# A change to a kernel

A Trainium2 kernel in raw Bass for eight cores. Each change is traced through the code before it is run; then its result is given, and at the end why.

## The inputs

From the reference program:

~~~python
D_MODEL = 2048
BATCH = 4
SEQ = 4096
DEPTH = 1
HEAD_DIM = 128
D_ATTN = D_MODEL // 2
N_ATTN_HEADS = D_ATTN // HEAD_DIM
D_GMLP = D_MODEL - D_ATTN
N_GMLP_HEADS = D_GMLP // HEAD_DIM
D_MIX = D_ATTN + D_GMLP
CHUNK = 128
Q_BLOCK = 128
D_FF = 4 * D_MODEL
EPS = 1e-6
def setup_inputs(seed: int = 0) -> dict:
    key = jax.random.key(seed)
    ks = jax.random.split(key, 20)
    L = DEPTH
    nrm = jax.random.normal
    x = nrm(ks[0], (BATCH, SEQ, D_MODEL), jnp.float32)
    norm_mix_g = 1.0 + 0.02 * nrm(ks[1], (L, D_MODEL), jnp.float32)
    w_qkv = nrm(ks[2], (L, D_MODEL, 3 * D_ATTN), jnp.float32) * D_MODEL ** -0.5
    w_f = nrm(ks[3], (L, D_MODEL, N_ATTN_HEADS), jnp.float32) * 0.1 * D_MODEL ** -0.5
    w_g = nrm(ks[4], (L, D_MODEL, 2 * D_GMLP), jnp.float32) * D_MODEL ** -0.5
    w_in = jnp.concatenate([w_qkv, w_f, w_g], axis=-1)
    b_f = jax.random.uniform(ks[5], (L, N_ATTN_HEADS), jnp.float32, 1.0, 5.0)
    gmlp_ln_g = 1.0 + 0.02 * nrm(ks[6], (L, D_GMLP), jnp.float32)
    gmlp_ln_b = 0.02 * nrm(ks[7], (L, D_GMLP), jnp.float32)
    w_s = nrm(ks[8], (L, N_GMLP_HEADS, CHUNK, CHUNK), jnp.float32) * CHUNK ** -0.5
    b_s = 1.0 + 0.1 * nrm(ks[9], (L, N_GMLP_HEADS, CHUNK), jnp.float32)
    attn_out_g = 1.0 + 0.02 * nrm(ks[10], (L, D_ATTN), jnp.float32)
    gmlp_out_g = 1.0 + 0.02 * nrm(ks[11], (L, D_GMLP), jnp.float32)
    w_out = nrm(ks[12], (L, D_MIX, D_MODEL), jnp.float32) * D_MIX ** -0.5
    norm_ffn_g = 1.0 + 0.02 * nrm(ks[13], (L, D_MODEL), jnp.float32)
    w_ff1 = nrm(ks[14], (L, D_MODEL, D_FF), jnp.float32) * D_MODEL ** -0.5
    w_ff2 = nrm(ks[15], (L, D_FF, D_MODEL), jnp.float32) * D_FF ** -0.5
    norm_final_g = 1.0 + 0.02 * nrm(ks[16], (D_MODEL,), jnp.float32)
    return {"x": x, "norm_mix_g": norm_mix_g, "w_in": w_in, "b_f": b_f,
            "gmlp_ln_g": gmlp_ln_g, "gmlp_ln_b": gmlp_ln_b, "w_s": w_s, "b_s": b_s,
            "attn_out_g": attn_out_g, "gmlp_out_g": gmlp_out_g, "w_out": w_out,
            "norm_ffn_g": norm_ffn_g, "w_ff1": w_ff1, "w_ff2": w_ff2,
            "norm_final_g": norm_final_g}
~~~

## The kernel

This version passes the check below. Parts that the changes do not touch are left out, as marked.

~~~python
import contextlib
import numpy as np
import concourse.bass as bass
import concourse.mybir as mybir
from concourse.bass_utils import run_bass_kernel_spmd
F32 = mybir.dt.float32
BF16 = mybir.dt.bfloat16
U8 = mybir.dt.uint8
I32 = mybir.dt.int32
AF = mybir.ActivationFunctionType
ALU = mybir.AluOpType
BIG = 30000.0
EPS = 1e-6
GELU = AF.Gelu_apprx_tanh
DM = 2048
NH = 8
DFF = 8192
NCH = 4
KC = DM // 128
DA = NH * 128
EC = 2 * NH
NOWN = NCH * 512
# ... lines 23 to 26 left out
NDG = DM // 512
NFG = DFF // 2048
# ... lines 29 to 32 left out
class Arena:
# ... lines 34 to 38 left out
        self.off = 0
        self.n = 0
    def alloc(self, name, shape, dtype):
        nb = (4 if dtype == F32 else 2) * int(np.prod(shape[1:]))
        off = (self.off + 31) // 32 * 32
        assert off + nb <= self.size, "SBUF arena overflow at %s: %d + %d > %d" % (name, off, nb, self.size)
        self.n += 1
        t = self.nc.alloc_sbuf_tensor_at("%s_%d" % (name, self.n), list(shape), dtype, offset=self.base + off)
        self.off = off + nb
        return t
class Chain:
    def __init__(self, e, sem):
        self.e, self.sem, self.n = e, sem, 0
    def did(self, ins):
        ins.then_inc(self.sem, 1)
        self.n += 1
    def settle(self):
        self.e.wait_ge(self.sem, self.n)
def build():
    nc = bass.Bass("TRN2", target_bir_lowering=False)
    def din(name, shape):
        return nc.dram_tensor(name, list(shape), F32, kind="ExternalInput").ap()
    x_own = din("x_own", [NOWN, DM])
# ... lines 62 to 69 left out
    gfin_d = din("gfin", [1, DM])
# ... lines 71 to 77 left out
    out_d = nc.dram_tensor("out", [NOWN, DM], F32, kind="ExternalOutput").ap()
    def dscr(name, shape):
        return nc.dram_tensor(name, list(shape), BF16, kind="Internal").ap()
# ... lines 81 to 83 left out
    MTs = dscr("MTs", [EC, 128, NOWN])
# ... lines 85 to 90 left out
    pieces = {}
    def mk_piece(name, src):
        pieces[name] = (dscr("wb_" + name, [128, 16, 512]), src.rearrange("(c p) n -> p c n", p=128))
    out_names = ["out%d" % d for d in range(NDG)]
    cast_order = list(out_names)
    for dg in range(NDG):
        mk_piece(out_names[dg], w_out[:, dg * 512:(dg + 1) * 512])
    for fg in range(NFG):
        for fq in range(4):
            c0 = fg * 2048 + fq * 512
            mk_piece("ff1_%d_%d" % (fg, fq), w_ff1[:, c0:c0 + 512])
            cast_order.append("ff1_%d_%d" % (fg, fq))
        for dg in range(NDG):
            mk_piece("ff2_%d_%d" % (fg, dg), w_ff2[fg * 2048:(fg + 1) * 2048, dg * 512:(dg + 1) * 512])
# ... lines 105 to 128 stand in the diff
    ones_f = A.alloc("ones_f", [128, 128], F32)
    ones_b = A.alloc("ones_b", [128, 128], BF16)
    tri_f = A.alloc("tri_f", [128, 128], F32)
    tri_b = A.alloc("tri_b", [128, 128], BF16)
    par = A.alloc("par", [128, 4], F32)
    g1col = A.alloc("g1col", [128, KC], F32)
    g2col = A.alloc("g2col", [128, KC], F32)
# ... lines 136 to 144 left out
    RR = A.alloc("RR", [128, 2, NOWN // 128], F32)
# ... lines 146 to 149 left out
    W = [A.alloc("W%d" % i, [128, KC, 512], BF16) for i in range(4)]
# ... lines 151 to 155 left out
    A.off = vst_off
# ... lines 157 to 160 left out
    A.off = ut_off
    wsTf = A.alloc("wsTf", [128, NH, 128], F32)
    A.off = ut_end
# ... lines 164 to 171 left out
    A.off = x_off
# ... lines 173 to 179 left out
    A.off = mark
# ... lines 181 to 188 left out
    gates_end = A.off
# ... lines 190 to 192 left out
    Dm = A.alloc("Dm", [128, 3, NOWN // 128, 128], BF16)
    Fqb = [A.alloc("Fqb%d" % i, [128, NOWN], F32) for i in range(2)]
    NSB = 4
    Tb = [A.alloc("Tb%d" % i, [128, 512], F32) for i in range(NSB)]
    Pb = [A.alloc("Pb%d" % i, [128, 512], BF16) for i in range(NSB)]
    Lc = [A.alloc("Lc%d" % i, [128, 512], F32) for i in range(2)]
# ... lines 199 to 213 stand in the diff
    ost = [A.alloc("ost%d" % i, [128, DM], F32) for i in range(2)]
    assert A.off <= end_off
    A.off = end_off
    rj_off = A.off
    junk2 = A.alloc("junk2", [128, DM], BF16)
# ... lines 219 to 224 stand in the diff
    PS_T, PS_R, PS_F, PS_SQ = (0, 1), (2, 3, 4, 5), 6, 0
    use_no = {}
    use_by = []
    use_cnt = []
    n_by = {"D": 0, "A": 0}
    def then_use(kind, t, pi, b):
        by = "D" if kind in "kq" else "A"
        n_by[by] += 1
        use_no[kind, t, pi, b] = len(use_by)
        use_by.append(by)
        use_cnt.append(n_by[by])
# ... lines 236 to 274 left out
    for qi in range(NCH):
        unit_end.append(8 * (qi + 1) + (unit_end[-1] if unit_end else 0))
    n_head = NI // NH
    masks_to = []
    for it in items:
        masks_to.append((masks_to[-1] if masks_to else 0) + (it[6] is not None))
    NU = NH * NCH
    def geom(it):
        h, qi, n, nkb, s, masked, dg = it
        c0 = 0 if dg is None else dg * 128
        return c0, 512 - c0, qi * 512 + c0
    with contextlib.ExitStack() as es:
        def sem(name):
            return es.enter_context(nc.semaphore(name))
# ... lines 289 to 295 stand in the diff
        s_hb = [[sem("head%d_%s" % (i, k)) for k in ("k", "v", "q")] for i in range(2)]
        s_ast = [sem("ast_out%d" % i) for i in range(2)]
        s_gfin, s_mT = sem("gfin"), sem("mT")
        s_x1 = [sem("x1_%d" % i) for i in range(2)]
        s_out = [sem("out%d" % i) for i in range(2)]
        s_pool0, s_cst = sem("pool_consts"), sem("dve_consts")
        s_mm, s_f, s_tr = sem("group_done"), sem("f_done"), sem("transposed")
        s_mix, s_ssq = sem("mixed"), sem("ssq_done")
        s_evD, s_evA, s_fe, s_hT = sem("emptied_dve"), sem("emptied_act"), sem("f_emptied"), sem("hT_ready")
        s_sq, s_xn, s_dv = sem("x_squared"), sem("x_normed"), sem("dve_chain")
        s_vln, s_t1, s_gm, s_sqb, s_mw, s_ssqe = sem("vln"), sem("t1"), sem("gm"), sem("gm_squared"), sem("mst_written"), sem("ssq_emptied")
        s_lfe, s_lfl, s_cum, s_FH = sem("gate_exp"), sem("gate_log"), sem("gate_cum"), sem("FH_ready")
        s_S, s_T, s_P, s_M, s_PV = sem("S"), sem("T"), sem("P"), sem("P_masked"), sem("PV")
        s_Dm, s_fqp, s_Fqb = sem("Dm"), sem("Fq_psum"), sem("Fqb")
        s_lnl = sem("ln_sums")
        s_lc, s_an, s_asq, s_astw, s_ssqa, s_ssqd = sem("Lc"), sem("an"), sem("asq"), sem("ast"), sem("ssqa"), sem("ssqa_added")
        s_RR = sem("RR")
        s_op, s_ope = sem("outproj"), sem("outproj_added")
        s_f1, s_relu, s_aT = sem("ff1"), sem("relu"), sem("aT")
        s_f2, s_f2e = sem("ff2"), sem("ff2_added")
        s_h2s, s_h2n, s_tr2, s_h2T = sem("x1_squared"), sem("x1_normed"), sem("x1_transposed"), sem("h2T")
        s_fs, s_fo = sem("final_squared"), sem("final_out")
        block = es.enter_context(nc.Block())
        s_done = {"op": s_op, "f1": s_f1, "f2": s_f2}
# ... lines 320 to 332 left out
        def attention_over(e):
            e.wait_ge(s_PV, NI)
            e.wait_ge(s_P, NI)
            e.wait_ge(s_lc, NU)
            e.wait_ge(s_ssqd, NU)
            e.wait_ge(s_RR, 1)
            e.wait_ge(s_ast[0], 16 * (NU // 2))
            e.wait_ge(s_ast[1], 16 * (NU // 2))
        @block.sync
        def _(e):
            for dst, src in ((par[:, 0:1], par_d[:]), (g1col[:], g1col_d[:]), (g2col[:], g2col_d[:]), (gacol[:], gacol_d[:]),
                             (ggcol[:], ggcol_d[:]), (bfb[:], bf_d[0:1, :].partition_broadcast(128)), (wsTf[:], wsT_d[:])):
                e.dma_start(out=dst, in_=src).then_inc(s_const, 16)
            for n in range(4 * NT):
                tt, b = ORDER[n // 4], n % 4
                src, r0 = (x_own, tt * 512) if tt < NCH else (x_ext, (tt - NCH) * 512)
                if n >= 2:
                    e.wait_ge(s_xn, n - 1)
                e.dma_start(out=xin[n % 2][:], in_=src[r0 + b * 128:r0 + (b + 1) * 128, :]).then_inc(s_x[n % 2], 16)
            e.wait_ge(s_xn, 4 * NT)
            e.wait_ge(s_tr, 8 * NT)
# ... lines 354 to 368 stand in the diff
                i = h % 2
                if h >= 2:
                    e.wait_ge(s_PV, (h - 1) * n_head)
# ... lines 372 to 398 stand in the diff
        @block.tensor
# ... lines 400 to 409 stand in the diff
            def x_transpose(oi, b, half):
                n = 8 * oi + 2 * b + half
                e.wait_ge(s_xn, 4 * oi + b + 1)
                if n >= 2:
                    e.wait_ge(s_hT, n - 1)
                for c in range(8):
                    k = half * 8 + c
                    ins = e.transpose(out=psb(PS_T[half])[:, c * 128:(c + 1) * 128], in_=xnb[b][:, k * 128:(k + 1) * 128], identity=ident_b[:])
                ins.then_inc(s_tr, 1)
            def by_feature(kind, t, pi, j, hTt):
# ... lines 420 to 423 left out
                for c in range(KC):
                    ins = e.matmul(ps[PS_R[n % 4]][:], lhsT=W[w_slot[name]][:, c, j * 128:(j + 1) * 128], rhs=hTt[:, c, :], start=(c == 0), stop=(c == KC - 1))
                ins.then_inc(s_mm, 1)
            def by_token(kind, t, pi, b, hTt):
# ... lines 428 to 431 left out
                for c in range(KC):
                    ins = e.matmul(ps[PS_R[n % 4]][:], lhsT=hTt[:, c, b * 128:(b + 1) * 128], rhs=W[w_slot[name]][:, c, :], start=(c == 0), stop=(c == KC - 1))
                ins.then_inc(s_mm, 1)
            def mix(g):
                e.wait_ge(s_vln, g + 1)
                for hh in range(2):
# ... lines 438 to 440 left out
                    for j in range(4):
                        h = hh * 4 + j
                        ins = e.matmul(ps[bank][:, j * 128:(j + 1) * 128], lhsT=vln[g % 2][:, h * 128:(h + 1) * 128], rhs=wsT[:, h, :], start=True, stop=True)
                    ins.then_inc(s_mix, 1)
            def gm_squares(g):
                e.wait_ge(s_sqb, 2 * g + 2)
                for h in range(NH):
                    ins = e.matmul(ps[PS_SQ][:, g:g + 1], lhsT=sqb[:, g % 2, h, :], rhs=ones_b[:, 0:1], start=(h == 0), stop=(h == NH - 1))
                ins.then_inc(s_ssq, 1)
# ... lines 450 to 452 left out
            for oi in range(NT):
# ... lines 454 to 465 left out
                for b in range(4):
                    for c in range(KC):
                        ins = e.matmul(ps[PS_F][:, b * NH:(b + 1) * NH], lhsT=hTt[:, c, b * 128:(b + 1) * 128], rhs=Wf[:, c, :],
                                       start=(c == 0), stop=(c == KC - 1))
                ins.then_inc(s_f, 1)
# ... lines 471 to 494 left out
            e.matmul(ps[0][:, 0:NBLK * NH], lhsT=tri_f[:], rhs=LF[:].rearrange("p s h -> p (s h)"), start=True, stop=True).then_inc(s_cum, 1)
            e.matmul(ps[1][:, 0:NBLK * NH], lhsT=ones_f[:], rhs=LF[:].rearrange("p s h -> p (s h)"), start=True, stop=True).then_inc(s_cum, 1)
            def Fq_chunk(h, qc, bank):
# ... lines 498 to 500 left out
                for x in range(3):
                    ins = e.matmul(ps[bank][:], lhsT=ones_b[:], rhs=Dm[:, x, qc * 4:(qc + 1) * 4, :].rearrange("p b t -> p (b t)"),
                                   start=(x == 0), stop=(x == 2))
                ins.then_inc(s_fqp, 1)
            def S(g):
                h, qi, n, nkb, s, masked, dg = items[g]
# ... lines 507 to 514 left out
            def attn_squares(u):
                e.wait_ge(s_asq, u + 1)
                la = PS_O[u % 2][1]
                for b in range(4):
                    ins = e.matmul(ps[la][:, b:b + 1], lhsT=asq[u % 2][:, b * 128:(b + 1) * 128], rhs=ones_b[:, 0:1], start=True, stop=True)
                ins.then_inc(s_ssqa, 1)
# ... lines 521 to 525 left out
            for g, (h, qi, n, nkb, s, masked, dg) in enumerate(items):
# ... lines 527 to 546 left out
                if dg is not None:
# ... lines 548 to 551 left out
                e.matmul(ps[oa][:, c0:c0 + N], lhsT=Vh[h % 2][:, s, :], rhs=pb[:, 0:N], start=(n == 0), stop=(n == nkb - 1))
                e.matmul(ps[la][:, c0:c0 + N], lhsT=ones_b[:], rhs=pb[:, 0:N], start=(n == 0), stop=(n == nkb - 1)).then_inc(s_PV, 1)
            attn_squares(NU - 1)
            def outproj(tt):
                e.wait_ge(s_mT, 16 * (tt + 1))
                if tt == 0:
# ... lines 558 to 586 stand in the diff
                    e.wait_ge(s_ope, 16 * (tt + 1))
                for fq in range(4):
                    slot = piece()
                    for j in range(4):
                        n = (tt * NFG + fg) * 16 + fq * 4 + j
                        if n >= 4:
                            e.wait_ge(s_relu, n - 3)
                        for c in range(KC):
                            ins = e.matmul(ps[n % 4][:], lhsT=slot[:, c, j * 128:(j + 1) * 128], rhs=h2T[:, c, :], start=(c == 0), stop=(c == KC - 1))
# ... lines 596 to 612 stand in the diff
                    if fg + 1 < NFG:
                        ff1(tt, fg + 1)
# ... lines 615 to 622 stand in the diff
                n = 4 * oi + b
                e.wait_ge(s_x[n % 2], 16 * (n // 2 + 1))
                if n >= 1:
                    e.wait_ge(s_sq, n)
                e.activation(out=junk[:], in_=xin[n % 2][:], func=AF.Square, accum_out=st4[:, b:b + 1]).then_inc(s_sq, 1)
            n_kst = [0]
# ... lines 629 to 633 left out
            def from_bank(kind, t, pi, b, out, func):
                n = use_no[kind, t, pi, b]
                e.wait_ge(s_mm, n + 1)
                e.activation(out=out, in_=ps[PS_R[n % 4]][:], func=func).then_inc(s_evA, 1)
            def gm_square(g):
                if g >= 2:
                    e.wait_ge(s_ssq, g - 1)
                for hh in range(2):
                    e.wait_ge(s_gm, 2 * g + hh + 1)
                    e.activation(out=sqb[:, g % 2, hh * 4:(hh + 1) * 4, :], in_=t1[hh][:], func=AF.Square).then_inc(s_sqb, 1)
# ... lines 644 to 666 left out
            def gm_store(t):
                e.wait_ge(s_mw, 8 * (t + 1))
                e.dma_start(out=MTs[NH:2 * NH, :, t * 512:(t + 1) * 512].rearrange("h p t -> p h t"), in_=mst[:]).then_inc(s_mst, 16)
# ... lines 670 to 694 left out
            def Fq_copy(h, qc, bank):
                e.wait_ge(s_fqp, NQC * h + qc + 1)
                e.activation(out=Fqb[h % 2][:, qc * 512:(qc + 1) * 512], in_=ps[bank][:], func=AF.Copy).then_inc(s_Fqb, 1)
            def unit_sums(u):
# ... lines 699 to 701 left out
                e.activation(out=Lc[u % 2][:], in_=ps[PS_O[u % 2][1]][:], func=AF.Ln).then_inc(s_lnl, 1)
# ... lines 703 to 714 left out
                e.activation(out=Pb[g % NSB][:, 0:N], in_=Tb[g % NSB][:, 0:N], func=AF.Exp, bias=bias, scale=1.0).then_inc(s_P, 1)
                if u >= 1 and n == 1:
                    unit_sums(u - 1)
                if qi == 1 and 4 <= n < 4 + NQC and h + 1 < NH:
                    Fq_copy(h + 1, n - 4, PS_O[(u + 1) % 2][1])
            unit_sums(NU - 1)
# ... lines 721 to 727 stand in the diff
                        e.wait_ge(s_fs, 4 * (tt - 1))
                    if b >= 1:
                        e.wait_ge(s_h2s, 4 * tt + b)
                    e.activation(out=junk2[:], in_=x1b[tt % 2][:, b, :], func=AF.Square, accum_out=st8[:, b:b + 1]).then_inc(s_h2s, 1)
            def relu(tt, fg):
                if fg == 0:
                    e.wait_ge(s_h2s, 4 * (tt + 1))
# ... lines 735 to 763 stand in the diff
            def rsqrt(dst, src, n, last):
                ta, tb = rsA[:, 0:n], rsB[:, 0:n]
                own.did(e.tensor_single_scalar(out=ta.bitcast(I32), in_=src.bitcast(I32), scalar=1, op=ALU.arith_shift_right))
                own.settle()
                own.did(e.tensor_scalar(out=dst.bitcast(I32), in0=ta.bitcast(I32), scalar1=-1.0, scalar2=float(0x5f3759df), op0=ALU.mult, op1=ALU.add))
                own.settle()
                for i in range(3):
                    own.did(e.tensor_tensor(out=tb, in0=dst, in1=dst, op=ALU.mult))
                    own.settle()
                    own.did(e.tensor_tensor(out=tb, in0=tb, in1=src, op=ALU.mult))
                    own.settle()
                    own.did(e.tensor_scalar(out=tb, in0=tb, scalar1=-0.5, scalar2=1.5, op0=ALU.mult, op1=ALU.add))
                    own.settle()
                    ins = e.tensor_tensor(out=dst, in0=dst, in1=tb, op=ALU.mult)
                    if i == 2 and last is not None:
                        ins.then_inc(last, 1)
                    else:
                        own.did(ins)
                        own.settle()
            def x_norm(oi, b):
# ... lines 784 to 790 left out
                e.tensor_scalar(out=xnb[b][:], in0=xin[n % 2][:], scalar1=st4[:, 4 + b:5 + b], scalar2=None, op0=ALU.mult).then_inc(s_xn, 1)
            def hT_from_psum(oi):
                for b in range(4):
                    for half in range(2):
                        e.wait_ge(s_tr, 8 * oi + 2 * b + half + 1)
                        e.tensor_tensor(out=hT[oi % 4][:, half * 8:half * 8 + 8, b * 128:(b + 1) * 128],
                                        in0=psb(PS_T[half])[:, 0:1024].rearrange("p (c t) -> p c t", c=8),
                                        in1=g1col[:, half * 8:half * 8 + 8].unsqueeze(2).to_broadcast([128, 8, 128]), op=ALU.mult).then_inc(s_hT, 1)
            n_kst = [0]
            def to_kst(kind, t, pi, j):
# ... lines 801 to 806 left out
                e.tensor_copy(out=kst[k % 2][:, j, :], in_=ps[PS_R[n % 4]][:]).then_inc(s_evD, 1)
            e.wait_ge(s_pool0, 4)
            e.tensor_copy(out=ident_b[:], in_=ident_f[:]).then_inc(s_cst, 1)
# ... lines 810 to 813 left out
            e.tensor_scalar(out=par[:, 1:2], in0=par[:, 0:1], scalar1=-1.0, scalar2=1.0, op0=ALU.mult, op1=ALU.add).then_inc(s_cst, 1)
            e.tensor_scalar(out=par[:, 2:3], in0=par[:, 0:1], scalar1=-1.0, scalar2=BIG, op0=ALU.add, op1=ALU.mult).then_inc(s_cst, 1)
            e.tensor_tensor(out=wsT[:], in0=wsTf[:], in1=tri_f[:].unsqueeze(1).to_broadcast([128, NH, 128]), op=ALU.mult).then_inc(s_cst, 1)
# ... lines 817 to 820 left out
            for oi, tt in enumerate(ORDER):
# ... lines 822 to 829 left out
                e.tensor_tensor(out=LF[:, tt * 4:(tt + 1) * 4, :], in0=ps[PS_F][:, 0:4 * NH].rearrange("p (b h) -> p b h", b=4),
                                in1=bfb[:].unsqueeze(1).to_broadcast([128, 4, NH]), op=ALU.add).then_inc(s_fe, 1)
# ... lines 832 to 925 left out
            def T(g):
                h, qi, n, nkb, s, masked, dg = items[g]
# ... lines 928 to 933 left out
                e.scalar_tensor_tensor(out=Tb[g % NSB][:, 0:N], in0=ps[PS_S[g % NSB]][:, 0:N], scalar=SCALE, in1=Fqb[h % 2][:, q0:q0 + N],
                                       op0=ALU.mult, op1=ALU.add).then_inc(s_T, 1)
            def unit_out(u):
# ... lines 937 to 940 left out
                e.tensor_tensor(out=an[u % 2][:], in0=ps[oa][:], in1=Lc[u % 2][:], op=ALU.mult).then_inc(s_an, 1)
# ... lines 942 to 945 left out
                e.tensor_tensor(out=SSQ[:, 0, qi * 4:(qi + 1) * 4], in0=SSQ[:, 0, qi * 4:(qi + 1) * 4], in1=ps[la][:, 0:4], op=ALU.add).then_inc(s_ssqd, 1)
            T(0)
            T(1)
            for g, (h, qi, n, nkb, s, masked, dg) in enumerate(items):
# ... lines 950 to 952 left out
                if dg is not None:
                    e.wait_ge(s_P, g + 1)
                    pb = Pb[g % NSB]
                    e.tensor_tensor(out=pb[:, 0:128], in0=pb[:, 0:128], in1=tri_b[:], op=ALU.mult).then_inc(s_M, 1)
# ... lines 957 to 960 left out
            e.wait_ge(s_ssqe, 1)
            own.did(e.tensor_scalar(out=RR0[:], in0=SSQ[:], scalar1=1.0 / DA, scalar2=EPS, op0=ALU.mult, op1=ALU.add))
            own.settle()
            rsqrt(RR[:].rearrange("p a b -> p (a b)"), RR0[:].rearrange("p a b -> p (a b)"), 2 * (NOWN // 128), s_RR)
            attention_over(e)
# ... lines 966 to 998 stand in the diff
                        e.wait_ge(s_out[i], 16 * 2 * tt)
                if fg >= 2:
# ... lines 1001 to 1032 stand in the diff
                    if fg + 1 < NFG:
# ... lines 1034 to 1044 stand in the diff
            own.did(e.memset(ones_f[:], 1.0))
            own.did(e.memset(ident_f[:], 1.0))
            own.settle()
            own.did(e.affine_select(out=ident_f[:], in_=ident_f[:], pattern=[[-1, 128]], compare_op=ALU.is_equal, fill=0.0, base=0, channel_multiplier=1))
            own.did(e.affine_select(out=tri_f[:], in_=ones_f[:], pattern=[[1, 128]], compare_op=ALU.is_ge, fill=0.0, base=0, channel_multiplier=-1))
            def load_w(name):
# ... lines 1051 to 1054 left out
            def cast(count, after, every):
                for i in range(count):
# ... lines 1057 to 1059 left out
                    e.dma_start(out=pieces[name][0][:], in_=pieces[name][1]).then_inc(s_cast[name], 16)
# ... lines 1061 to 1073 left out
            def gate_diagonals(h):
                if h >= 1:
                    e.wait_ge(s_fqp, NQC * h)
                for x in range(3):
                    e.tensor_tensor(out=Dm[:, x], in0=ident_b[:].unsqueeze(1).to_broadcast([128, NOWN // 128, 128]),
                                    in1=FH[:, x, :, h:h + 1].to_broadcast([128, NOWN // 128, 128]), op=ALU.mult).then_inc(s_Dm, 1)
            def unit_store(u):
# ... lines 1081 to 1085 left out
                e.tensor_tensor(out=asq[u % 2][:], in0=an[u % 2][:], in1=an[u % 2][:], op=ALU.mult).then_inc(s_asq, 1)
                e.tensor_scalar(out=ast[u % 2][:], in0=an[u % 2][:], scalar1=gacol[:, h:h + 1], scalar2=1.0, op0=ALU.mult, op1=ALU.mult).then_inc(s_astw, 1)
                e.wait_ge(s_astw, u + 1)
                e.dma_start(out=MTs[h, :, qi * 512:(qi + 1) * 512], in_=ast[u % 2][:]).then_inc(s_ast[u % 2], 16)
# ... lines 1090 to 1139 left out
~~~

## The check

Each version is built for the chip and then run in the instruction-level simulator with its race detector on. The run must end, and the outputs must be finite and agree with the reference within bounds. A version can fail by a data race, a semaphore race, a deadlock, NaN or inf, wrong values, a read of memory that it has not written, or a refusal by the build. The simulator fills memory that was never written with NaN and refuses most reads of bytes that still belong to an earlier tile.

## Change 1, to the kernel above

~~~diff
--- before.py
+++ after.py
@@ -105,24 +105,40 @@
             cast_order.append("ff2_%d_%d" % (fg, dg))
     ring_order = []
     done = {"op": 0, "f1": 0, "f2": 0}
-    def then_piece(name, by, groups):
-        done[by] += groups
-        ring_order.append((name, by, done[by]))
-    def out_pieces():
-        for name in out_names:
-            then_piece(name, "op", 4)
-    out_pieces()
+    n_slot = [0] * 5
+    n_ring = [0]
+    def then_piece(name, by, upto, slot=None):
+        if slot is None:
+            slot = n_ring[0] % 3
+            n_ring[0] += 1
+        n_slot[slot] += 1
+        ring_order.append((name, slot, n_slot[slot], by, upto))
+    def pieces_in_turn(names, by):
+        for name in names:
+            done[by] += 4
+            then_piece(name, by, done[by])
+    def pieces_at_once(names, by, at, slot):
+        for i, name in enumerate(names):
+            then_piece(name, by, done[by] + 13 + i, slot if i == at else None)
+        done[by] += 16
+    pieces_at_once(out_names, "op", 3, 3)
     for tt in range(NCH):
-        for fq in range(4):
-            then_piece("ff1_0_%d" % fq, "f1", 4)
+        pieces_in_turn(["ff1_0_%d" % fq for fq in range(4)], "f1")
         for fg in range(NFG):
             if fg + 1 < NFG:
-                for fq in range(4):
-                    then_piece("ff1_%d_%d" % (fg + 1, fq), "f1", 4)
+                pieces_in_turn(["ff1_%d_%d" % (fg + 1, fq) for fq in range(4)], "f1")
             if fg == NFG - 1 and tt + 1 < NCH:
-                out_pieces()
-            for dg in range(NDG):
-                then_piece("ff2_%d_%d" % (fg, dg), "f2", 4)
+                pieces_in_turn(out_names, "op")
+            if fg == NFG - 1 and tt == NCH - 1:
+                pieces_at_once(["ff2_%d_%d" % (fg, dg) for dg in range(NDG)], "f2", 2, 4)
+            else:
+                pieces_in_turn(["ff2_%d_%d" % (fg, dg) for dg in range(NDG)], "f2")
+    def out_stage(tt, b):
+        return (ost_last if tt == NCH - 1 else ost)[b % 2]
+    def by_block(at_once):
+        return [(dg, b) for b in range(4) for dg in range(NDG)] if at_once else [(dg, b) for dg in range(NDG) for b in range(4)]
+    op_order = [by_block(tt == 0) for tt in range(NCH)]
+    f2_order = [[by_block(tt == NCH - 1 and fg == NFG - 1) for fg in range(NFG)] for tt in range(NCH)]
     A = Arena(nc, 207 * 1024)
     ident_f = A.alloc("ident_f", [128, 128], F32)
     ident_b = A.alloc("ident_b", [128, 128], BF16)
@@ -199,15 +215,19 @@
     an = [A.alloc("an%d" % i, [128, 512], F32) for i in range(2)]
     asq = [A.alloc("asq%d" % i, [128, 512], BF16) for i in range(2)]
     ast = [A.alloc("ast%d" % i, [128, 512], BF16) for i in range(2)]
+    attn_end = A.off
     A.off = mark
-    wring = [A.alloc("wring%d" % i, [128, 16, 512], BF16) for i in range(3)]
-    gfin_b = A.alloc("gfin_b", [128, DM], F32)
+    x1_1_off = A.off
+    wring3 = A.alloc("wring3", [128, 16, 512], BF16)
+    A.off = x1_1_off
+    x1_1 = A.alloc("x1_1", [128, 4, DM], F32)
+    h2T = A.alloc("h2T", [128, KC, 512], BF16)
     mT = A.alloc("mT", [128, EC, 512], BF16)
-    x1b = [A.alloc("x1_%d" % i, [128, 4, DM], F32) for i in range(2)]
-    h2T = A.alloc("h2T", [128, KC, 512], BF16)
     at_off = A.off
     aT = [A.alloc("aT%d" % i, [128, 16, 512], BF16) for i in range(2)]
     end_off = A.off
+    A.off = at_off
+    ost_last = [A.alloc("ost_last%d" % i, [128, DM], F32) for i in range(2)]
     A.off = at_off
     xnb2 = [A.alloc("xnb2_%d" % i, [128, DM], BF16) for i in range(4)]
     A.off = at_off + 16 * 512 * 2
@@ -219,6 +239,14 @@
     A.off = rj_off
     rtmp = [A.alloc("rtmp%d" % i, [128, 512], F32) for i in range(2)]
     st8 = A.alloc("st8", [128, 16], F32)
+    assert A.off >= attn_end
+    x1_0_off = A.off
+    wring4 = A.alloc("wring4", [128, 16, 512], BF16)
+    A.off = x1_0_off
+    x1_0 = A.alloc("x1_0", [128, 4, DM], F32)
+    x1b = [x1_0, x1_1]
+    gfin_b = A.alloc("gfin_b", [128, DM], F32)
+    wring = [A.alloc("wring%d" % i, [128, 16, 512], BF16) for i in range(3)] + [wring3, wring4]
     ps = [nc.alloc_psum_tensor("ps%d" % i, [128, 512], F32) for i in range(8)]
     def psb(i):
         return ps[i][:].bitcast(BF16)
@@ -289,7 +317,7 @@
         s_cast = {name: sem("cast_" + name) for name in cast_order}
         s_const, s_gconst = sem("consts"), sem("gmlp_consts")
         s_w = {name: sem("w_" + name) for name in list(w_slot) + ["f"]}
-        s_ring = [sem("ring%d" % i) for i in range(3)]
+        s_ring = [sem("ring%d" % i) for i in range(5)]
         s_x = [sem("xin%d" % i) for i in range(2)]
         s_kst = [sem("kst%d" % i) for i in range(2)]
         s_vst, s_mst = sem("vst"), sem("mst")
@@ -354,15 +382,19 @@
             for dst, src in ((lng_b[:], lng_d[0:1, :].partition_broadcast(128)), (lnb_b[:], lnb_d[0:1, :].partition_broadcast(128)),
                              (bsb[:].rearrange("p h t -> p (h t)"), bs_d[0:1, :].partition_broadcast(128))):
                 e.dma_start(out=dst, in_=src).then_inc(s_gconst, 16)
-            ring = [0]
+            ring, last = [0], {}
             def fill_ring(upto):
                 while ring[0] < min(upto, len(ring_order)):
-                    k = ring[0]
-                    name = ring_order[k][0]
+                    name, slot, n, by, upto = ring_order[ring[0]]
                     e.wait_ge(s_cast[name], 16)
-                    if k >= 3:
-                        e.wait_ge(s_done[ring_order[k - 3][1]], ring_order[k - 3][2])
-                    e.dma_start(out=wring[k % 3][:], in_=pieces[name][0][:]).then_inc(s_ring[k % 3], 16)
+                    if slot in last:
+                        e.wait_ge(s_done[last[slot][0]], last[slot][1])
+                    elif slot == 3:
+                        attention_over(e)
+                    elif slot == 4:
+                        e.wait_ge(s_fo, 4 * (NCH - 1))
+                    e.dma_start(out=wring[slot][:], in_=pieces[name][0][:]).then_inc(s_ring[slot], 16)
+                    last[slot] = (by, upto)
                     ring[0] += 1
             projections_over(e)
             def load_head(h):
@@ -372,27 +404,33 @@
                 e.dma_start(out=KTh[i][:], in_=KTs[h, :, :]).then_inc(s_hb[i][0], 16)
                 e.dma_start(out=Vh[i][:], in_=Vs[:, h * 128:(h + 1) * 128].rearrange("(s p) d -> p s d", p=128)).then_inc(s_hb[i][1], 16)
                 e.dma_start(out=QTh[i][:], in_=QTs[h, :, :]).then_inc(s_hb[i][2], 16)
-            for h in range(NH):
+            def load_merged(tt):
+                if tt >= 1:
+                    e.wait_ge(s_op, 16 * tt)
+                e.dma_start(out=mT[:], in_=MTs[:, :, tt * 512:(tt + 1) * 512].rearrange("c p t -> p c t")).then_inc(s_mT, 16)
+            def load_x1(tt):
+                if tt == 1:
+                    e.wait_ge(s_op, 16)
+                if tt >= 2:
+                    e.wait_ge(s_fo, 4 * (tt - 1))
+                e.dma_start(out=x1b[tt % 2][:], in_=x_own[tt * 512:(tt + 1) * 512, :].rearrange("(b p) d -> p b d", p=128)).then_inc(s_x1[tt % 2], 16)
+            load_head(0)
+            load_head(1)
+            load_x1(0)
+            e.dma_start(out=gfin_b[:], in_=gfin_d[0:1, :].partition_broadcast(128)).then_inc(s_gfin, 16)
+            fill_ring(3)
+            for h in range(2, NH):
                 load_head(h)
             attention_over(e)
-            e.dma_start(out=gfin_b[:], in_=gfin_d[0:1, :].partition_broadcast(128)).then_inc(s_gfin, 16)
-            def load_inputs(tt):
-                if tt >= 1:
-                    e.wait_ge(s_op, NDG * 4 * tt)
-                if tt >= 2:
-                    e.wait_ge(s_fo, 4 * (tt - 1))
-                e.dma_start(out=mT[:], in_=MTs[:, :, tt * 512:(tt + 1) * 512].rearrange("c p t -> p c t")).then_inc(s_mT, 16)
-                e.dma_start(out=x1b[tt % 2][:], in_=x_own[tt * 512:(tt + 1) * 512, :].rearrange("(b p) d -> p b d", p=128)).then_inc(s_x1[tt % 2], 16)
-            load_inputs(0)
-            pos = 0
-            fill_ring(pos + 6)
-            pos += 4
+            load_merged(0)
+            pos = 4
             for tt in range(NCH):
                 if tt + 1 < NCH:
-                    load_inputs(tt + 1)
-                per = 8 * NFG + (4 if tt + 1 < NCH else 0)
-                pos += per
-                fill_ring(pos + 2)
+                    fill_ring(pos + 12)
+                    load_merged(tt + 1)
+                    fill_ring(pos + 16)
+                    load_x1(tt + 1)
+                pos += 8 * NFG + (4 if tt + 1 < NCH else 0)
             fill_ring(len(ring_order))
             for i in range(2):
                 e.wait_ge(s_out[i], 16 * (2 * NCH))
@@ -400,10 +438,10 @@
         def _(e):
             ring = [0]
             def piece():
-                k = ring[0]
+                name, slot, n, by, upto = ring_order[ring[0]]
                 ring[0] += 1
-                e.wait_ge(s_ring[k % 3], 16 * (k // 3 + 1))
-                return wring[k % 3]
+                e.wait_ge(s_ring[slot], 16 * n)
+                return wring[slot]
             def bank_free(n):
                 if n >= 4:
                     e.wait_ge(s_evD if use_by[n - 4] == "D" else s_evA, use_cnt[n - 4])
@@ -558,29 +596,31 @@
                     e.wait_ge(s_ssqd, NU)
                 else:
                     e.wait_ge(s_relu, 64 * tt)
-                for dg in range(NDG):
-                    slot = piece()
-                    for b in range(4):
-                        n = (tt * NDG + dg) * 4 + b
-                        pa, pg = 2 * (n % 2), 2 * (n % 2) + 1
-                        if n >= 2:
-                            e.wait_ge(s_ope, n - 1)
-                        for c in range(NH):
-                            e.matmul(ps[pa][:], lhsT=mT[:, c, b * 128:(b + 1) * 128], rhs=slot[:, c, 0:512], start=(c == 0), stop=(c == NH - 1))
-                        for c in range(NH):
-                            ins = e.matmul(ps[pg][:], lhsT=mT[:, NH + c, b * 128:(b + 1) * 128], rhs=slot[:, NH + c, 0:512], start=(c == 0), stop=(c == NH - 1))
-                        ins.then_inc(s_op, 1)
-            def x1_transposes(tt):
-                for b in range(4):
-                    e.wait_ge(s_h2n, 4 * tt + b + 1)
-                    for half in range(2):
-                        n = 8 * tt + 2 * b + half
-                        if n >= 2:
-                            e.wait_ge(s_h2T, n - 1)
-                        for c in range(8):
-                            k = half * 8 + c
-                            ins = e.transpose(out=psb(4 + half)[:, c * 128:(c + 1) * 128], in_=xnb2[b][:, k * 128:(k + 1) * 128], identity=ident_b[:])
-                        ins.then_inc(s_tr2, 1)
+                slot = {}
+                for i, (dg, b) in enumerate(op_order[tt]):
+                    n = 16 * tt + i
+                    pa, pg = 2 * (n % 2), 2 * (n % 2) + 1
+                    if dg not in slot:
+                        slot[dg] = piece()
+                    if n >= 2:
+                        e.wait_ge(s_ope, n - 1)
+                    for c in range(NH):
+                        e.matmul(ps[pa][:], lhsT=mT[:, c, b * 128:(b + 1) * 128], rhs=slot[dg][:, c, 0:512], start=(c == 0), stop=(c == NH - 1))
+                    for c in range(NH):
+                        ins = e.matmul(ps[pg][:], lhsT=mT[:, NH + c, b * 128:(b + 1) * 128], rhs=slot[dg][:, NH + c, 0:512], start=(c == 0), stop=(c == NH - 1))
+                    ins.then_inc(s_op, 1)
+                    if tt == 0 and dg == NDG - 1 and b >= 1:
+                        x1_transpose(0, b - 1, 0)
+                        x1_transpose(0, b - 1, 1)
+            def x1_transpose(tt, b, half):
+                n = 8 * tt + 2 * b + half
+                e.wait_ge(s_h2n, 4 * tt + b + 1)
+                if n >= 2:
+                    e.wait_ge(s_h2T, n - 1)
+                for c in range(8):
+                    k = half * 8 + c
+                    ins = e.transpose(out=psb(4 + half)[:, c * 128:(c + 1) * 128], in_=xnb2[b][:, k * 128:(k + 1) * 128], identity=ident_b[:])
+                ins.then_inc(s_tr2, 1)
             def ff1(tt, fg):
                 if fg == 0:
                     e.wait_ge(s_h2T, 8 * (tt + 1))
@@ -596,17 +636,21 @@
                         ins.then_inc(s_f1, 1)
             def ff2(tt, fg):
                 e.wait_ge(s_aT, (tt * NFG + fg + 1) * 16)
-                for dg in range(NDG):
-                    slot = piece()
-                    for b in range(4):
-                        n = (tt * NFG + fg) * 16 + dg * 4 + b
-                        if n >= 2:
-                            e.wait_ge(s_f2e, n - 1)
-                        for c in range(16):
-                            ins = e.matmul(ps[6 + n % 2][:], lhsT=aT[fg % 2][:, c, b * 128:(b + 1) * 128], rhs=slot[:, c, 0:512], start=(c == 0), stop=(c == 15))
-                        ins.then_inc(s_f2, 1)
+                slot = {}
+                for i, (dg, b) in enumerate(f2_order[tt][fg]):
+                    n = (tt * NFG + fg) * 16 + i
+                    if dg not in slot:
+                        slot[dg] = piece()
+                    if n >= 2:
+                        e.wait_ge(s_f2e, n - 1)
+                    for c in range(16):
+                        ins = e.matmul(ps[6 + n % 2][:], lhsT=aT[fg % 2][:, c, b * 128:(b + 1) * 128], rhs=slot[dg][:, c, 0:512], start=(c == 0), stop=(c == 15))
+                    ins.then_inc(s_f2, 1)
+                    if fg == NFG - 1 and tt + 1 < NCH and 4 <= i < 12:
+                        x1_transpose(tt + 1, (i - 4) // 2, (i - 4) % 2)
             outproj(0)
-            x1_transposes(0)
+            x1_transpose(0, 3, 0)
+            x1_transpose(0, 3, 1)
             for tt in range(NCH):
                 ff1(tt, 0)
                 for fg in range(NFG):
@@ -615,8 +659,6 @@
                     if fg == NFG - 1 and tt + 1 < NCH:
                         outproj(tt + 1)
                     ff2(tt, fg)
-                if tt + 1 < NCH:
-                    x1_transposes(tt + 1)
         @block.scalar
         def _(e):
             def x_square(oi, b):
@@ -721,7 +763,7 @@
             attention_over(e)
             def x1_square(tt):
                 for b in range(4):
-                    e.wait_ge(s_ope, 16 * tt + 12 + b + 1)
+                    e.wait_ge(s_ope, 16 * tt + op_order[tt].index((NDG - 1, b)) + 1)
                     if tt >= 1:
                         e.wait_ge(s_aT, 64 * tt)
                     if tt >= 2:
@@ -735,29 +777,36 @@
                     if tt >= 1:
                         e.wait_ge(s_fs, 4 * tt)
                 for i in range(16):
+                    if tt >= 1 and fg == 0 and 1 <= i <= 4:
+                        out_store(tt - 1, i - 1)
                     n = (tt * NFG + fg) * 16 + i
                     e.wait_ge(s_f1, n + 1)
                     if n >= 2:
                         e.wait_ge(s_aT, n - 1)
                     e.activation(out=rtmp[n % 2][:], in_=ps[n % 4][:], func=AF.Relu).then_inc(s_relu, 1)
-            def final(tt):
-                for b in range(4):
-                    e.wait_ge(s_f2e, 64 * tt + 60 + b + 1)
-                    if b >= 1:
-                        e.wait_ge(s_fs, 4 * tt + b)
-                    elif tt + 1 < NCH:
-                        e.wait_ge(s_h2s, 4 * tt + 8)
-                    e.activation(out=junk2[:], in_=x1b[tt % 2][:, b, :], func=AF.Square, accum_out=st8[:, 8 + b:9 + b]).then_inc(s_fs, 1)
-                    e.wait_ge(s_fo, 4 * tt + b + 1)
-                    r0 = tt * 512 + b * 128
-                    e.dma_start(out=out_d[r0:r0 + 128, :], in_=ost[b % 2][:]).then_inc(s_out[b % 2], 16)
+            def final_square(tt, b):
+                e.wait_ge(s_f2e, 64 * tt + 48 + f2_order[tt][NFG - 1].index((NDG - 1, b)) + 1)
+                if b >= 1:
+                    e.wait_ge(s_fs, 4 * tt + b)
+                elif tt + 1 < NCH:
+                    e.wait_ge(s_h2s, 4 * tt + 8)
+                else:
+                    e.wait_ge(s_aT, 64 * NCH)
+                e.activation(out=junk2[:], in_=x1b[tt % 2][:, b, :], func=AF.Square, accum_out=st8[:, 8 + b:9 + b]).then_inc(s_fs, 1)
+            def out_store(tt, b):
+                e.wait_ge(s_fo, 4 * tt + b + 1)
+                r0 = tt * 512 + b * 128
+                e.dma_start(out=out_d[r0:r0 + 128, :], in_=out_stage(tt, b)[:]).then_inc(s_out[b % 2], 16)
             x1_square(0)
             for tt in range(NCH):
                 for fg in range(NFG):
                     relu(tt, fg)
                 if tt + 1 < NCH:
                     x1_square(tt + 1)
-                final(tt)
+                for b in range(4):
+                    final_square(tt, b)
+                    if tt == NCH - 1:
+                        out_store(tt, b)
         @block.vector
         def _(e):
             own = Chain(e, s_dv)
@@ -966,33 +1015,36 @@
             def outproj_add(tt):
                 x1 = x1b[tt % 2]
                 e.wait_ge(s_x1[tt % 2], 16 * (tt // 2 + 1))
-                for dg in range(NDG):
-                    for b in range(4):
-                        n = (tt * NDG + dg) * 4 + b
-                        pa, pg = 2 * (n % 2), 2 * (n % 2) + 1
-                        bi = tt * 4 + b
-                        xs = x1[:, b, dg * 512:(dg + 1) * 512]
-                        e.wait_ge(s_op, n + 1)
-                        own.did(e.scalar_tensor_tensor(out=xs, in0=ps[pa][:], scalar=RR[:, 0, bi:bi + 1], in1=xs, op0=ALU.mult, op1=ALU.add))
-                        own.settle()
-                        e.scalar_tensor_tensor(out=xs, in0=ps[pg][:], scalar=RR[:, 1, bi:bi + 1], in1=xs, op0=ALU.mult, op1=ALU.add).then_inc(s_ope, 1)
-            def x1_norm(tt):
-                x1 = x1b[tt % 2]
-                if tt >= 1:
+                for i, (dg, b) in enumerate(op_order[tt]):
+                    n = 16 * tt + i
+                    pa, pg = 2 * (n % 2), 2 * (n % 2) + 1
+                    bi = tt * 4 + b
+                    xs = x1[:, b, dg * 512:(dg + 1) * 512]
+                    e.wait_ge(s_op, n + 1)
+                    own.did(e.scalar_tensor_tensor(out=xs, in0=ps[pa][:], scalar=RR[:, 0, bi:bi + 1], in1=xs, op0=ALU.mult, op1=ALU.add))
+                    own.settle()
+                    e.scalar_tensor_tensor(out=xs, in0=ps[pg][:], scalar=RR[:, 1, bi:bi + 1], in1=xs, op0=ALU.mult, op1=ALU.add).then_inc(s_ope, 1)
+                    if tt == 0 and b >= 1:
+                        if dg == 0:
+                            x1_scale(0, b - 1, 1)
+                        if dg == 1:
+                            x1_norm(0, b - 1)
+                        if b >= 2 and dg >= 2:
+                            h2T_from_psum(0, b - 2, dg - 2)
+            def x1_scale(tt, b, n):
+                e.wait_ge(s_h2s, 4 * tt + b + n)
+                own.did(e.tensor_scalar(out=st8[:, b:b + n], in0=st8[:, b:b + n], scalar1=1.0 / DM, scalar2=EPS, op0=ALU.mult, op1=ALU.add))
+                own.settle()
+                rsqrt(st8[:, 4 + b:4 + b + n], st8[:, b:b + n], n, None)
+            def x1_norm(tt, b):
+                if b == 0 and tt >= 1:
                     e.wait_ge(s_f2, (tt * NFG - 1) * 16)
-                for b in range(4):
-                    e.wait_ge(s_h2s, 4 * tt + b + 1)
-                    own.did(e.tensor_scalar(out=st8[:, b:b + 1], in0=st8[:, b:b + 1], scalar1=1.0 / DM, scalar2=EPS, op0=ALU.mult, op1=ALU.add))
-                    own.settle()
-                    rsqrt(st8[:, 4 + b:5 + b], st8[:, b:b + 1], 1, None)
-                    e.tensor_scalar(out=xnb2[b][:], in0=x1[:, b, :], scalar1=st8[:, 4 + b:5 + b], scalar2=None, op0=ALU.mult).then_inc(s_h2n, 1)
-            def h2T_from_psum(tt):
-                for b in range(4):
-                    for half in range(2):
-                        e.wait_ge(s_tr2, 8 * tt + 2 * b + half + 1)
-                        e.tensor_tensor(out=h2T[:, half * 8:half * 8 + 8, b * 128:(b + 1) * 128],
-                                        in0=psb(4 + half)[:, 0:1024].rearrange("p (c t) -> p c t", c=8),
-                                        in1=g2col[:, half * 8:half * 8 + 8].unsqueeze(2).to_broadcast([128, 8, 128]), op=ALU.mult).then_inc(s_h2T, 1)
+                e.tensor_scalar(out=xnb2[b][:], in0=x1b[tt % 2][:, b, :], scalar1=st8[:, 4 + b:5 + b], scalar2=None, op0=ALU.mult).then_inc(s_h2n, 1)
+            def h2T_from_psum(tt, b, half):
+                e.wait_ge(s_tr2, 8 * tt + 2 * b + half + 1)
+                e.tensor_tensor(out=h2T[:, half * 8:half * 8 + 8, b * 128:(b + 1) * 128],
+                                in0=psb(4 + half)[:, 0:1024].rearrange("p (c t) -> p c t", c=8),
+                                in1=g2col[:, half * 8:half * 8 + 8].unsqueeze(2).to_broadcast([128, 8, 128]), op=ALU.mult).then_inc(s_h2T, 1)
             def square(tt, fg):
                 if fg == 1 and tt >= 1:
                     for i in range(2):
@@ -1001,32 +1053,49 @@
                     e.wait_ge(s_f2, (tt * NFG + fg - 1) * 16)
                 for i in range(16):
                     n = (tt * NFG + fg) * 16 + i
+                    if tt >= 1 and fg == 0 and i < 4:
+                        final_out(tt - 1, i)
                     e.wait_ge(s_relu, n + 1)
                     e.tensor_tensor(out=aT[fg % 2][:, i, :], in0=rtmp[n % 2][:], in1=rtmp[n % 2][:], op=ALU.mult).then_inc(s_aT, 1)
             def ff2_add(tt, fg):
                 x1 = x1b[tt % 2]
-                for dg in range(NDG):
-                    for b in range(4):
-                        n = (tt * NFG + fg) * 16 + dg * 4 + b
-                        xs = x1[:, b, dg * 512:(dg + 1) * 512]
-                        e.wait_ge(s_f2, n + 1)
-                        e.tensor_tensor(out=xs, in0=ps[6 + n % 2][:], in1=xs, op=ALU.add).then_inc(s_f2e, 1)
-            def final(tt):
-                x1 = x1b[tt % 2]
-                for b in range(4):
-                    n = 4 * tt + b
-                    e.wait_ge(s_fs, n + 1)
-                    own.did(e.tensor_scalar(out=st8[:, 8 + b:9 + b], in0=st8[:, 8 + b:9 + b], scalar1=1.0 / DM, scalar2=EPS, op0=ALU.mult, op1=ALU.add))
-                    own.settle()
-                    rsqrt(st8[:, 12 + b:13 + b], st8[:, 8 + b:9 + b], 1, None)
-                    if b >= 2:
-                        e.wait_ge(s_out[b % 2], 16 * (2 * tt + 1))
-                    e.scalar_tensor_tensor(out=ost[b % 2][:], in0=x1[:, b, :], scalar=st8[:, 12 + b:13 + b], in1=gfin_b[:], op0=ALU.mult,
-                                           op1=ALU.mult).then_inc(s_fo, 1)
+                for i, (dg, b) in enumerate(f2_order[tt][fg]):
+                    n = (tt * NFG + fg) * 16 + i
+                    xs = x1[:, b, dg * 512:(dg + 1) * 512]
+                    e.wait_ge(s_f2, n + 1)
+                    e.tensor_tensor(out=xs, in0=ps[6 + n % 2][:], in1=xs, op=ALU.add).then_inc(s_f2e, 1)
+                    if fg == NFG - 1 and tt + 1 < NCH:
+                        if i == 0:
+                            x1_scale(tt + 1, 0, 4)
+                        elif i < 5:
+                            x1_norm(tt + 1, i - 1)
+                        elif i < 13:
+                            h2T_from_psum(tt + 1, (i - 5) // 2, (i - 5) % 2)
+                    if fg == NFG - 1 and tt == NCH - 1 and b >= 1:
+                        if dg == 0:
+                            final_scale(tt, b - 1, 1)
+                        elif dg == 1:
+                            final_out(tt, b - 1)
+            def final_scale(tt, b, n):
+                e.wait_ge(s_fs, 4 * tt + b + n)
+                own.did(e.tensor_scalar(out=st8[:, 8 + b:8 + b + n], in0=st8[:, 8 + b:8 + b + n], scalar1=1.0 / DM, scalar2=EPS, op0=ALU.mult, op1=ALU.add))
+                own.settle()
+                rsqrt(st8[:, 12 + b:12 + b + n], st8[:, 8 + b:8 + b + n], n, None)
+            def final_out(tt, b):
+                if b == 0 and tt + 1 < NCH:
+                    e.wait_ge(s_f2, 64 * (tt + 1))
+                if b >= 2:
+                    e.wait_ge(s_out[b % 2], 16 * (2 * tt + 1))
+                e.scalar_tensor_tensor(out=out_stage(tt, b)[:], in0=x1b[tt % 2][:, b, :], scalar=st8[:, 12 + b:13 + b], in1=gfin_b[:], op0=ALU.mult,
+                                       op1=ALU.mult).then_inc(s_fo, 1)
             e.wait_ge(s_gfin, 16)
             outproj_add(0)
-            x1_norm(0)
-            h2T_from_psum(0)
+            for half in range(2):
+                h2T_from_psum(0, 2, half)
+            x1_scale(0, 3, 1)
+            x1_norm(0, 3)
+            for half in range(2):
+                h2T_from_psum(0, 3, half)
             for tt in range(NCH):
                 square(tt, 0)
                 for fg in range(NFG):
@@ -1034,11 +1103,11 @@
                         square(tt, fg + 1)
                     if fg == NFG - 1 and tt + 1 < NCH:
                         outproj_add(tt + 1)
-                        x1_norm(tt + 1)
                     ff2_add(tt, fg)
                 if tt + 1 < NCH:
-                    h2T_from_psum(tt + 1)
-                final(tt)
+                    final_scale(tt, 0, 4)
+            final_scale(NCH - 1, 3, 1)
+            final_out(NCH - 1, 3)
         @block.gpsimd
         def _(e):
             own = Chain(e, s_pool0)
~~~

### Trace

**Step 1. The hunks in order.**
- Ring planning: `ring_order` entries become `(name, slot, n, by, upto)`. Slots 0–2 rotate; slot 3 is for one piece of out-projection 0, slot 4 for one piece of the last ff2. `op_order`/`f2_order` are new.
- SBUF: `x1_1`, `h2T`, `mT` and `aT` at `mark`; `wring3` overlays `x1_1`; `ost_last` overlays `aT[0]`; `x1_0`, `wring4`, `gfin_b` and slots 0–2 go above `st8`.
- `s_ring` grows from 3 to 5 semaphores.
- Sync queue: new `fill_ring`; `load_inputs` is split into `load_merged` and `load_x1`; x1, gfin and ring loads move ahead of heads 2–7.
- Tensor queue: `piece()`, out-projection and ff2 by the new orders, transposes interleaved.
- Scalar queue: changed wait values, `out_store` split from `final_square`.
- Vector queue: scale, norm, transpose evacuation and final output interleaved.

**Step 2. The ring table.** For `pieces_at_once(out_names, "op", 3, 3)`, `done["op"]` is 0 and each call passes `done[by] + 13 + i`, with the slot forced at `i == 3`:
- entry 0: (out0, slot 0, n 1, op, 13)
- entry 1: (out1, slot 1, n 1, op, 14)
- entry 2: (out2, slot 2, n 1, op, 15)
- entry 3: (out3, slot 3, n 1, op, 16)

Then ff1_0 takes entries 4–7 with f1 thresholds 4, 8, 12, 16. With four ff1/ff2 groups the total is 4 + 3·36 + 32 = 144. Are 13..16 right for block-major order? In `by_block(True)` the last block b=3 covers groups 12..15, so piece dg is finished at count 13+dg. The table itself is sound.

**Step 3. SBUF.** From `mark`: x1_1 32 KiB, h2T 16, mT 16, aT 32, so `end_off` is 96 KiB above it. Next come junk2/rtmp at 4 KiB, st8 at 64 bytes, x1_0 32, gfin_b 8, three ring slots 48. That is about 188 KiB, from the same pieces as the old layout (48+8+16+64+16+32+4). Capacity does not grow. Can early x1_0 or ring loads land on attention buffers? `assert A.off >= attn_end` stands just before x1_0 and closes it, provided it holds; the sizes in lines 181–192 are left out.

**Step 4. Early loads against projections.** `projections_over(e)` precedes `load_head(0)`, and the new loads follow it on the same queue. Its body is left out, so whether it covers every byte now written above `attn_end` cannot be settled from print.

**Step 5. `fill_ring`, run by hand.** The lines are `def fill_ring(upto):`, `while ring[0] < min(upto, len(ring_order)):` and `name, slot, n, by, upto = ring_order[ring[0]]`. The unpack writes a name `upto`, and the loop bound is that same local name. Does the bound survive the first trip? The first call is `fill_ring(3)`:
- Trip 1: ring[0]=0 < min(3,144). The unpack sets upto=13. It waits for out0's cast and loads slot 0. ring[0]=1.
- Trip 2: 1 < min(13,144). upto=14, slot 1. ring[0]=2.
- Trip 3: 2 < 14. upto=15, slot 2. ring[0]=3.
- Test: the intended bound 3 would stop here, but the test is 3 < min(15,144), which is true.
- Trip 4: entry 3 gives slot=3, upto=16. Slot 3 is not in `last`, so `elif slot == 3:` runs `attention_over(e)`.

So the builder emits the attention waits into the sync queue inside the first `fill_ring`, ahead of `for h in range(2, NH): load_head(h)`.

**Step 6. What those waits need.** `attention_over` begins with `e.wait_ge(s_PV, NI)`, and later asks `e.wait_ge(s_ast[0], 16 * (NU // 2))`: every item of all eight heads. `s_PV` is incremented only by the second matmul of each item. The matmul reads `Vh[h % 2]`, and heads 2–7 reach `KTh`, `Vh` and `QTh` only through `load_head`, on the sync queue, behind this wait. The loads counted by `s_hb` for head 2 never issue.

The tensor queue's waits on `s_hb` fall in the left-out lines 507–514 and 527–546. The semaphores are incremented only in `load_head`, and the buffer pair is reused with a `s_PV` wait for h ≥ 2, so a load/use handshake is the evident purpose of these three semaphores per buffer. With it, `s_PV` stops at 2·n_head items and sync stops at `NI = 8·n_head`.

Could another queue break the cycle? Only sync defines and calls `load_head`. The scalar and vector queues reach their own `attention_over` only after attention, and gpsimd's printed attention work follows the units. Nothing printed releases sync. The cycle is sync → `s_PV` → tensor → `s_hb` → sync.

**Step 7. Further trips of the same call.** After entry 3, upto is 16 and ring[0] is 4, so the loop goes on: entry 4 reads `upto`=4 and ring[0] becomes 5; 5 < 4 is false and the call ends. That entry also waits for `s_op` on slot 0 before `load_merged(0)` is issued, so out-projection would lack `mT`. This is a second cycle behind the first: `mT` is loaded only by the later `load_merged(0)`.

**Step 8. The casts.** `fill_ring(3)` also waits on `s_cast` of out0..out2 before head 2 loads. `cast_order` starts with those names, but where gpsimd places its `cast(...)` calls is left out. This can be neither confirmed nor closed; it would only be another hang.

**Step 9. x1 reuse.** `x1_1` overlays `wring3`, whose last reader is out-projection 0; `load_x1(1)` waits `s_op` 16, which closes that. `wring4` overlays `x1_0`, last read by `final_out(2, 3)`; `e.wait_ge(s_fo, 4 * (NCH - 1))` is 12, the count after it.

**Step 10. Interleavings.** Out-projection 0 on the tensor queue transposes block b−1 after (dg=3, b). Vector runs `x1_scale(0, b-1, 1)` at dg=0 of block b, waiting `s_h2s` = b, which scalar raises from `op_order[0].index((3, b-1))+1` = 4b adds. Vector has then done 4b+1 adds, so this does not hang. `h2T_from_psum(0, b-2, ·)` needs transposes that follow group (3, b−1), already issued; this closes too. In ff2 of a middle tile, transpose t is issued after i = 4+t, while evacuation t comes at add i = 5+t, and `x1_norm` b comes at add b+1, ahead of need. The two-bank ff2 wait `s_f2e ≥ n-1` leaves room for that.

**Step 11. `ost_last`.** It overlays `aT[0]`. The last ff2 has fg=3 and reads `aT[1]`; `aT[0]` was last read by ff2 of fg=2, whose results vector has already added. The ordering holds.

**Step 12. Weighing.** The rebinding of `upto` in `fill_ring` occurs on every build and makes the first call emit the end-of-attention wait before heads 2–7 are loaded. It depends on no schedule. The uncertain items (coverage of `projections_over`, cast placement, the space assert) rest on unseen lines. The forecast is a deadlock: sync waiting on `s_PV` and the tensor queue waiting for head 2.

Verdict before the run: it deadlocks (chance of passing: 3 in 100).

### Result

The version deadlocked.

~~~text
DeadlockException: Deadlock detected!
simulate(): machine quiescent with 5 timeline(s) still parked — deadlock:
  Core 0: PE waits for SP, SP waits for PE.
  Core 0: PE is stuck at I-6826 (EventSemaphore, just before kernel.py:551): head0_k (Sem160) is 16 and must be >= 32. SP I-274 (DMACopy, kernel.py:404) would add 16, but comes 12 instructions after I-262, where SP is stuck; 2 more instructions would add to it.
  Core 0: SP is stuck at I-262 (EventSemaphore, just after kernel.py:396): PV (Sem202) is 157 and must be >= 640. PE I-6832 (Matmult, kernel.py:591) would add 1, but comes 6 instructions after I-6826, where PE is stuck; 482 more instructions would add to it.
  Core 0: ACT is stuck at I-20868 (EventSemaphore, just before kernel.py:757): T (Sem199) is 160 and must be >= 161. DVE I-26359 (TensorScalarPtr, kernel.py:983) would add 1, but comes 2 instructions after I-26357, where DVE is stuck; 479 more instructions would add to it.
  Core 0: PL is stuck at I-30215 (EventSemaphore, just before kernel.py:1155): an (Sem208) is 7 and must be >= 8. DVE I-26381 (TensorTensor, kernel.py:990) would add 1, but comes 24 instructions after I-26357, where DVE is stuck; 24 more instructions would add to it.
  Core 0: DVE is stuck at I-26357 (EventSemaphore, just before kernel.py:983): S (Sem198) is 160 and must be >= 161. PE I-6829 (Matmult, kernel.py:551) would add 1, but comes 3 instructions after I-6826, where PE is stuck; 479 more instructions would add to it.
~~~

## Trying a fix

Steps 5 and 6 found this fault. SP's stop at PV 157 of 640 is the early `attention_over(e)`; PE's stop at head0_k 16 of 32 awaits head 2. PV is three below 160, so S runs ahead. `fill_ring` must keep its bound apart from the unpacked `upto`.

~~~diff
--- before.py
+++ after.py
@@ -384,6 +384,6 @@
                 e.dma_start(out=dst, in_=src).then_inc(s_gconst, 16)
             ring, last = [0], {}
-            def fill_ring(upto):
-                while ring[0] < min(upto, len(ring_order)):
+            def fill_ring(count):
+                while ring[0] < min(count, len(ring_order)):
                     name, slot, n, by, upto = ring_order[ring[0]]
                     e.wait_ge(s_cast[name], 16)
~~~

With its own name the bound survives the unpacking: `fill_ring(3)` ends after slots 0 to 2, and heads 2 to 7 load. Entry 3 then follows `attention_over(e)`, and entry 4 follows `load_merged(0)`. No space or count changes. The risk is a second fault in the tile phase, which has not run yet; the printed bounds 16 and 20, the slot reuse and the interleaved waits all close by hand. Chance of passing: 89 in 100.

The patched version passed the check.

The run confirms that the rename cures the fault: the first call ends after slots 0 to 2, and the tile phase, which the deadlock had hidden, now runs to the end with correct outputs. It adds no wait and gives up no part of the change. `piece()` also unpacks `upto`, but has no such parameter or bound, so it needs no mending. The early loads and interleavings passed together, none tested alone; the patched version was not run on a chip.

## Why change 1 failed

The rule is Python's: a function has one local binding per name, and a `while` test is evaluated again on each trip, so unpacking into a parameter replaces the bound. Before the change the loop read `name = ring_order[k][0]` and indexed the other fields, so `upto` was never rebound; its first call also stood behind `attention_over(e)` and all head loads.

A chip would hang too (not run): each engine's stream waits on the other's semaphore, and the Trainium skill's page on debugging hangs lists unsatisfiable semaphore waits as a cause of hangs.

The trace in hindsight. The forecast of a deadlock was right, by the real cause; step 5 decided it.

Step 6 is false at "`s_PV` stops at 2·n_head items": with n_head = 640/8 = 80 that is 160, but the message gives 157, as PE blocks on the first `S` of head 2 with three PV still unissued. It is also false at "The matmul reads `Vh[h % 2]`": the second matmul, which adds to `s_PV`, reads `ones_b` and `pb`, and the first one reads `Vh`. Its cycle stands.

The wait on `s_hb` in step 6 rested on left-out lines; the message confirms it for `head0_k`. Step 8's doubt is settled for the failing run, where SP is past the cast waits of entries 0 to 3, and the patched version ran past every cast wait. Steps 3 and 4 (the assert, coverage by `projections_over`) rested on unseen lines; the patched version keeps that layout and early loading and passed. Step 7's second cycle is absent there, since the first call ends before entry 3.

To carry over. When a change unpacks a table entry inside a helper, check that no unpacked name is a parameter or local whose earlier value the helper still reads, such as its loop bound. Run the first call trip by trip, noting which waits a surplus trip emits ahead of later loads on that queue.
